# Rebalancing the opening chunk of both feed-forward passes: RMS statistics shared between ScalarE and VectorE, token forms moved earlier, gate and product steps re-timed

A Trainium2 kernel in raw Bass, reviewed for correctness before it was run.

## The reference

~~~python
import jax, jax.numpy as jnp
from jax import lax
import numpy as np
D_MODEL = 2048
BATCH = 1
SEQ = 256
DEPTH = 1
RMS_EPS = 1e-6
ROPE_THETA = 10000.0
MIX_WIDTH = D_MODEL
HG_WIDTH = MIX_WIDTH // 2
HG_DK = 128
HG_DV = 128
HG_HEADS = HG_WIDTH // HG_DV
HG_CHUNK = 64
NSA_WIDTH = MIX_WIDTH - HG_WIDTH
NSA_DH = 64
NSA_HEADS = NSA_WIDTH // NSA_DH
NSA_KV = 2
NSA_REP = NSA_HEADS // NSA_KV
CMP_LEN = 32
CMP_STRIDE = 16
CMP_HIDDEN = 256
SEL_LEN = 64
SEL_TOP = 16
WINDOW = 512
Q_BLOCK = 128
MEM_LEN = 256
X_HEADS = 4
X_DH = 128
D_FF = ((8 * D_MODEL // 3) + 255) // 256 * 256
IN_SIZES = (HG_HEADS * HG_DK, HG_HEADS * HG_DK, HG_WIDTH, HG_WIDTH,
            NSA_WIDTH,
            NSA_KV * NSA_DH, NSA_KV * NSA_DH,
            NSA_KV * NSA_DH, NSA_KV * NSA_DH,
            NSA_KV * NSA_DH, NSA_KV * NSA_DH,
            NSA_HEADS * 3)
D_IN = sum(IN_SIZES)
kernel_name = "hybrid_hgrn2_nsa_macaron_layer"
def rmsnorm(x, w):
    xf = x.astype(jnp.float32)
    y = xf * lax.rsqrt(jnp.mean(xf * xf, axis=-1, keepdims=True) + RMS_EPS)
    return (y * w.astype(jnp.float32)).astype(x.dtype)
def swiglu(h, w_gate, w_up, w_down):
    return (jax.nn.silu(h @ w_gate) * (h @ w_up)) @ w_down
def rope(t, positions):
    half = t.shape[-1] // 2
    inv = ROPE_THETA ** (-jnp.arange(half, dtype=jnp.float32) / half)
    ang = positions.astype(jnp.float32)[..., None] * inv
    cos, sin = jnp.cos(ang)[:, :, None, :], jnp.sin(ang)[:, :, None, :]
    tf = t.astype(jnp.float32)
    t1, t2 = tf[..., :half], tf[..., half:]
    return jnp.concatenate([t1 * cos - t2 * sin, t2 * cos + t1 * sin], axis=-1).astype(t.dtype)
def masked_softmax(s, mask):
    s = jnp.where(mask, s.astype(jnp.float32), -jnp.inf)
    m = jnp.max(s, axis=-1, keepdims=True)
    m = jnp.where(jnp.isfinite(m), m, 0.0)
    e = jnp.where(mask, jnp.exp(s - m), 0.0)
    return e / jnp.maximum(jnp.sum(e, axis=-1, keepdims=True), 1e-30)
def hgrn2_mix(q, f_logit, i, g, lb, norm_w):
    B, S = q.shape[:2]
    nc = S // HG_CHUNK
    lb = lb.reshape(HG_HEADS, HG_DK)
    f = lb + (1.0 - lb) * jax.nn.sigmoid(f_logit.astype(jnp.float32))
    logf = jnp.log(f)
    k = 1.0 - f
    def chunks(t, d):
        return t.astype(jnp.float32).reshape(B, nc, HG_CHUNK, HG_HEADS, d).transpose(1, 0, 3, 2, 4)
    causal = jnp.tril(jnp.ones((HG_CHUNK, HG_CHUNK), dtype=bool))[:, :, None]
    def step(state, inp):
        qc, kc, lfc, vc = inp
        b = jnp.cumsum(lfc, axis=2)
        o_inter = jnp.einsum('bhck,bhkv->bhcv', qc * jnp.exp(b), state)
        diff = b[:, :, :, None, :] - b[:, :, None, :, :]
        decay = jnp.exp(jnp.where(causal, diff, -jnp.inf))
        att = jnp.einsum('bhtk,bhsk,bhtsk->bhts', qc, kc, decay)
        o_intra = jnp.einsum('bhts,bhsv->bhtv', att, vc)
        b_last = b[:, :, -1:, :]
        new_state = jnp.exp(b_last[:, :, 0, :])[..., None] * state + \
            jnp.einsum('bhsk,bhsv->bhkv', kc * jnp.exp(b_last - b), vc)
        return new_state, o_inter + o_intra
    state0 = jnp.zeros((B, HG_HEADS, HG_DK, HG_DV), jnp.float32)
    _, o = lax.scan(step, state0, (chunks(q, HG_DK), chunks(k, HG_DK), chunks(logf, HG_DK), chunks(i, HG_DV)))
    o = o.transpose(1, 0, 3, 2, 4).reshape(B, S, HG_HEADS, HG_DV)
    o = o * lax.rsqrt(jnp.mean(o * o, axis=-1, keepdims=True) + RMS_EPS)
    o = o.reshape(B, S, HG_WIDTH) * norm_w.astype(jnp.float32) * jax.nn.silu(g.astype(jnp.float32))
    return o.astype(q.dtype)
def nsa_mix(q, kc_tok, vc_tok, ks, vs, kw, vw, gate_logits, pe, ck_w1, ck_w2, cv_w1, cv_w2):
    B, S = q.shape[:2]
    G, R, dh = NSA_KV, NSA_REP, NSA_DH
    scale = dh ** -0.5
    n_cmp = (S - CMP_LEN) // CMP_STRIDE + 1
    n_sel = S // SEL_LEN
    n_top = min(SEL_TOP, n_sel)
    n_qb = S // Q_BLOCK
    cidx = jnp.arange(n_cmp)[:, None] * CMP_STRIDE + jnp.arange(CMP_LEN)[None, :]
    def compress(tok, w1, w2):
        blocks = tok[:, cidx] + pe[None, None, :, None, :]
        blocks = blocks.transpose(0, 1, 3, 2, 4).reshape(B, n_cmp, G, CMP_LEN * dh)
        return (jax.nn.silu(blocks @ w1) @ w2).transpose(0, 2, 1, 3)
    kc = compress(kc_tok, ck_w1, ck_w2)
    vc = compress(vc_tok, cv_w1, cv_w2)
    c_start = jnp.arange(n_cmp) * CMP_STRIDE
    cmp_end = c_start + CMP_LEN - 1
    s_start = jnp.arange(n_sel) * SEL_LEN
    overlap = jnp.clip(jnp.minimum(c_start[:, None] + CMP_LEN, s_start[None, :] + SEL_LEN)
                       - jnp.maximum(c_start[:, None], s_start[None, :]), 0, None).astype(jnp.float32) / CMP_LEN
    to_bg = lambda t: t.transpose(0, 2, 1, 3)
    ksb = to_bg(ks).reshape(B, G, n_sel, SEL_LEN, dh)
    vsb = to_bg(vs).reshape(B, G, n_sel, SEL_LEN, dh)
    kw_pad = jnp.pad(to_bg(kw), ((0, 0), (0, 0), (WINDOW, 0), (0, 0)))
    vw_pad = jnp.pad(to_bg(vw), ((0, 0), (0, 0), (WINDOW, 0), (0, 0)))
    qg = q.reshape(B, S, G, R, dh).transpose(0, 2, 3, 1, 4)
    bidx = jnp.arange(B)[:, None, None, None]
    gidx = jnp.arange(G)[None, :, None, None]
    blk_ids = jnp.arange(n_sel)
    def block(qb_i):
        q0 = qb_i * Q_BLOCK
        qb = lax.dynamic_slice_in_dim(qg, q0, Q_BLOCK, axis=3)
        tpos = q0 + jnp.arange(Q_BLOCK)
        s_c = jnp.einsum('bgrqd,bgnd->bgrqn', qb, kc) * scale
        p_c = masked_softmax(s_c, cmp_end[None, :] <= tpos[:, None])
        o_c = jnp.einsum('bgrqn,bgnd->bgrqd', p_c.astype(vc.dtype), vc)
        imp = jnp.einsum('bgrqn,nj->bgqj', p_c, overlap)
        cur = tpos // SEL_LEN
        forced = (blk_ids[None, :] == 0) | (blk_ids[None, :] == cur[:, None]) | (blk_ids[None, :] == cur[:, None] - 1)
        future = blk_ids[None, :] > cur[:, None]
        score = jnp.where(forced, jnp.inf, jnp.where(future, -jnp.inf, imp))
        _, sel = lax.top_k(score, n_top)
        k_sel = ksb[bidx, gidx, sel]
        v_sel = vsb[bidx, gidx, sel].reshape(B, G, Q_BLOCK, n_top * SEL_LEN, dh)
        tok = sel[..., None] * SEL_LEN + jnp.arange(SEL_LEN)
        mask_s = (tok <= tpos[None, None, :, None, None]).reshape(B, G, 1, Q_BLOCK, n_top * SEL_LEN)
        s_s = jnp.einsum('bgrqd,bgqntd->bgrqnt', qb, k_sel).reshape(B, G, R, Q_BLOCK, n_top * SEL_LEN) * scale
        p_s = masked_softmax(s_s, mask_s)
        o_s = jnp.einsum('bgrqm,bgqmd->bgrqd', p_s.astype(v_sel.dtype), v_sel)
        kwb = lax.dynamic_slice_in_dim(kw_pad, q0, Q_BLOCK + WINDOW, axis=2)
        vwb = lax.dynamic_slice_in_dim(vw_pad, q0, Q_BLOCK + WINDOW, axis=2)
        kpos = q0 - WINDOW + jnp.arange(Q_BLOCK + WINDOW)
        dpos = tpos[:, None] - kpos[None, :]
        mask_w = (dpos >= 0) & (dpos < WINDOW) & (kpos[None, :] >= 0)
        s_w = jnp.einsum('bgrqd,bgkd->bgrqk', qb, kwb) * scale
        p_w = masked_softmax(s_w, mask_w)
        o_w = jnp.einsum('bgrqk,bgkd->bgrqd', p_w.astype(vwb.dtype), vwb)
        return jnp.stack([o_c, o_s, o_w], axis=0)
    outs = lax.map(block, jnp.arange(n_qb))
    outs = outs.transpose(1, 2, 0, 5, 3, 4, 6).reshape(3, B, S, NSA_HEADS, dh)
    gates = jax.nn.sigmoid(gate_logits.reshape(B, S, NSA_HEADS, 3)).transpose(3, 0, 1, 2)[..., None]
    o = jnp.sum(gates.astype(outs.dtype) * outs, axis=0)
    return o.reshape(B, S, NSA_WIDTH)
def mem_cross_attn(h, m, wq, wk, wv, wo):
    B, S, _ = h.shape
    M = m.shape[1]
    q = (h @ wq).reshape(B, S, X_HEADS, X_DH)
    k = (m @ wk).reshape(B, M, X_HEADS, X_DH)
    v = (m @ wv).reshape(B, M, X_HEADS, X_DH)
    s = jnp.einsum('bshd,bmhd->bhsm', q, k) * (X_DH ** -0.5)
    p = jax.nn.softmax(s.astype(jnp.float32), axis=-1).astype(v.dtype)
    o = jnp.einsum('bhsm,bmhd->bshd', p, v).reshape(B, S, X_HEADS * X_DH)
    return o @ wo
def setup_inputs(seed: int = 0) -> dict:
    key = jax.random.key(seed)
    k = jax.random.split(key, 30)
    f32 = jnp.float32
    L = DEPTH
    def w(kk, shape, fan_in):
        return jax.random.normal(kk, shape, f32) * fan_in ** -0.5
    def gain(kk, shape):
        return 1.0 + 0.01 * jax.random.normal(kk, shape, f32)
    x = jax.random.normal(k[0], (BATCH, SEQ, D_MODEL), f32)
    mem = jax.random.normal(k[1], (BATCH, MEM_LEN, D_MODEL), f32)
    positions = (jax.random.randint(k[2], (BATCH, 1), 0, 1024, dtype=jnp.int32)
                 + jnp.arange(SEQ, dtype=jnp.int32)[None, :]).astype(jnp.int32)
    return {
        'x': x, 'mem': mem, 'positions': positions,
        'ffn1_norm': gain(k[3], (L, D_MODEL)),
        'ffn1_w_gate': w(k[4], (L, D_MODEL, D_FF), D_MODEL),
        'ffn1_w_up': w(k[5], (L, D_MODEL, D_FF), D_MODEL),
        'ffn1_w_down': w(k[6], (L, D_FF, D_MODEL), D_FF),
        'mix_norm': gain(k[7], (L, D_MODEL)),
        'w_in': w(k[8], (L, D_MODEL, D_IN), D_MODEL),
        'hgrn_lb_logits': 0.5 * jax.random.normal(k[9], (L + 1, HG_HEADS * HG_DK), f32),
        'hgrn_out_norm': gain(k[10], (L, HG_WIDTH)),
        'nsa_cmp_pe': 0.1 * jax.random.normal(k[11], (L, CMP_LEN, NSA_DH), f32),
        'nsa_cmp_k_w1': w(k[12], (L, CMP_LEN * NSA_DH, CMP_HIDDEN), CMP_LEN * NSA_DH),
        'nsa_cmp_k_w2': w(k[13], (L, CMP_HIDDEN, NSA_DH), CMP_HIDDEN),
        'nsa_cmp_v_w1': w(k[14], (L, CMP_LEN * NSA_DH, CMP_HIDDEN), CMP_LEN * NSA_DH),
        'nsa_cmp_v_w2': w(k[15], (L, CMP_HIDDEN, NSA_DH), CMP_HIDDEN),
        'w_out': w(k[16], (L, MIX_WIDTH, D_MODEL), MIX_WIDTH),
        'xattn_norm': gain(k[17], (L, D_MODEL)),
        'mem_norm': gain(k[18], (L, D_MODEL)),
        'xattn_wq': w(k[19], (L, D_MODEL, X_HEADS * X_DH), D_MODEL),
        'xattn_wk': w(k[20], (L, D_MODEL, X_HEADS * X_DH), D_MODEL),
        'xattn_wv': w(k[21], (L, D_MODEL, X_HEADS * X_DH), D_MODEL),
        'xattn_wo': w(k[22], (L, X_HEADS * X_DH, D_MODEL), X_HEADS * X_DH),
        'ffn2_norm': gain(k[23], (L, D_MODEL)),
        'ffn2_w_gate': w(k[24], (L, D_MODEL, D_FF), D_MODEL),
        'ffn2_w_up': w(k[25], (L, D_MODEL, D_FF), D_MODEL),
        'ffn2_w_down': w(k[26], (L, D_FF, D_MODEL), D_FF),
        'final_norm': gain(k[27], (D_MODEL,)),
    }
def reference(x, mem, positions, ffn1_norm, ffn1_w_gate, ffn1_w_up, ffn1_w_down, mix_norm, w_in,
              hgrn_lb_logits, hgrn_out_norm, nsa_cmp_pe, nsa_cmp_k_w1, nsa_cmp_k_w2, nsa_cmp_v_w1,
              nsa_cmp_v_w2, w_out, xattn_norm, mem_norm, xattn_wq, xattn_wk, xattn_wv, xattn_wo,
              ffn2_norm, ffn2_w_gate, ffn2_w_up, ffn2_w_down, final_norm):
    B, S, _ = x.shape
    lb_all = jnp.cumsum(jax.nn.softmax(hgrn_lb_logits.astype(jnp.float32), axis=0), axis=0)
    split_at = [int(v) for v in np.cumsum(IN_SIZES)[:-1]]
    kv_heads = lambda t: t.reshape(B, S, NSA_KV, NSA_DH)
    for l in range(DEPTH):
        x = x + 0.5 * swiglu(rmsnorm(x, ffn1_norm[l]), ffn1_w_gate[l], ffn1_w_up[l], ffn1_w_down[l])
        h = rmsnorm(x, mix_norm[l])
        hq, hf, hi, hg, nq, nkc, nvc, nks, nvs, nkw, nvw, ngate = jnp.split(h @ w_in[l], split_at, axis=-1)
        o_hg = hgrn2_mix(hq.reshape(B, S, HG_HEADS, HG_DK), hf.reshape(B, S, HG_HEADS, HG_DK),
                         hi.reshape(B, S, HG_HEADS, HG_DV), hg, lb_all[l], hgrn_out_norm[l])
        o_nsa = nsa_mix(rope(nq.reshape(B, S, NSA_HEADS, NSA_DH), positions),
                        rope(kv_heads(nkc), positions), kv_heads(nvc),
                        rope(kv_heads(nks), positions), kv_heads(nvs),
                        rope(kv_heads(nkw), positions), kv_heads(nvw), ngate,
                        nsa_cmp_pe[l], nsa_cmp_k_w1[l], nsa_cmp_k_w2[l], nsa_cmp_v_w1[l], nsa_cmp_v_w2[l])
        x = x + jnp.concatenate([o_hg, o_nsa], axis=-1) @ w_out[l]
        x = x + mem_cross_attn(rmsnorm(x, xattn_norm[l]), rmsnorm(mem, mem_norm[l]),
                               xattn_wq[l], xattn_wk[l], xattn_wv[l], xattn_wo[l])
        x = x + 0.5 * swiglu(rmsnorm(x, ffn2_norm[l]), ffn2_w_gate[l], ffn2_w_up[l], ffn2_w_down[l])
    return rmsnorm(x, final_norm)
_drawn_inputs = setup_inputs
def setup_inputs(seed=0):
    import zlib
    import numpy as np
    out = dict(_drawn_inputs(seed))
    spreads = {}
    factors = {'ffn1_norm': 8.0,
     'mix_norm': 6.747,
     'hgrn_out_norm': 25.608,
     'nsa_cmp_pe': 10.021,
     'xattn_norm': 23.284,
     'mem_norm': 24.875,
     'ffn2_norm': 61.256,
     'final_norm': 31.838}
    for name, (base, spread) in spreads.items():
        noise = np.random.default_rng([zlib.crc32(name.encode()), seed]).standard_normal(out[name].shape)
        drawn = base * np.exp(spread * noise) if base else spread * noise
        out[name] = __import__('jax').numpy.asarray(drawn.astype(out[name].dtype))
    for name, factor in factors.items():
        out[name] = (out[name] * factor).astype(out[name].dtype)
    return out
~~~

## The kernel before

This version passed the check below.

Parts that the change does not touch are left out, as marked.

~~~python
from contextlib import ExitStack
import concourse.bass as bass
from concourse import mybir
P = 128
F32 = mybir.dt.float32
F32R = mybir.dt.float32r
I32 = mybir.dt.int32
U8 = mybir.dt.uint8
ALU = mybir.AluOpType
ACT = mybir.ActivationFunctionType
AX_X = mybir.AxisListType.X
D = 2048
SEQ = 256
NT = SEQ // P
MEM = 256
EPS = 1e-6
D_FF = 5632
HG_HEADS, HG_D = 8, 128
HG_W = HG_HEADS * HG_D
NSA_HEADS, NSA_KV, DH = 16, 2, 64
REP = NSA_HEADS // NSA_KV
CMP_LEN, CMP_STRIDE, CMP_HIDDEN = 32, 16, 256
N_CMP = (SEQ - CMP_LEN) // CMP_STRIDE + 1
CPAD = 16
X_HEADS, X_DH = 4, 128
D_IN = 4 * HG_W + NSA_HEADS * DH + 6 * NSA_KV * DH + NSA_HEADS * 3
C_NSA = 4 * HG_W
C_KV = NSA_HEADS * DH
C_GATE = C_KV + 6 * NSA_KV * DH
W_NSA = C_GATE + NSA_HEADS * 3
W_Z = (W_NSA + 63) // 64 * 64
NEG = -1e30
TWO_PI = 6.283185307179586
PI_A = 6.28125
PI_B = 0.00193500518798828125
PI_C = TWO_PI - PI_A - PI_B
ROUND = 12582912.0
NW = 512
KT_U = 2
SLOTS = 4
KD = D // P
KF = D_FF // P
U_G = KD // KT_U
U_D = KF // KT_U
FF_CHUNKS = D_FF // NW
D_CHUNKS = D // NW
IN_GROUPS = ([(C_NSA + C_KV, NW), (C_NSA + C_KV + NW, D_IN - C_NSA - C_KV - NW),
              (C_NSA, NW), (C_NSA + NW, NW)]
             + [(c, NW) for c in (1024, 1536, 0, 512, 2048, 2560, 3072, 3584)])
PAIRS = ((0, 1), (2, 3), (4, 5))
PAIR_AT = (0, 5, 10)
W_KT = [0] * KD
for _i, _p in enumerate(PAIR_AT):
    W_KT[_p], W_KT[_p + 1] = PAIRS[_i]
_rest = [p for p in range(KD) if p not in PAIR_AT and p - 1 not in PAIR_AT]
for _kt, _p in enumerate(_rest):
    W_KT[_p] = 2 * len(PAIRS) + _kt
U_CH = KD
MID_EV = PAIR_AT[-1]
TURN_H = MID_EV + 1
NP = len(PAIRS)
FORMS_AT = ((4, 5, 10), (7, 8, 10))
U_GU1 = 0
U_DN1 = U_GU1 + 2 * U_G * FF_CHUNKS
U_IN = U_DN1 + U_D * D_CHUNKS
CMP = -1
MID = ([(g, j) for g in range(5) for j in range(U_G)] + [(5, j) for j in range(6)]
       + [(CMP, j) for j in range(U_G)] + [(5, j) for j in range(6, U_G)]
       + [(g, j) for g in range(6, len(IN_GROUPS)) for j in range(U_G)])
OUT_ORDER = ([(n, j) for n in (0, 1) for j in (4, 5)] + [(n, j) for n in (0, 1) for j in (6, 7)]
             + [(n, j) for n in (2, 3) for j in (4, 5, 6, 7)])
OUT_NSA = len(OUT_ORDER)
OUT_COLS = (2, 3, 0, 1)
OUT_ORDER += [(n, j) for n in OUT_COLS for j in range(4)]
U_CMP = U_IN + MID.index((CMP, 0))
U_OUT = U_IN + len(MID)
FILL_ROPE, FILL_ROPED, FILL_Q, FILL_K, FILL_CMP = 1, 2, 2, 2, U_G
FILL_HID, FILL_KV, FILL_SC, FILL_PC = 2, 2, 2, 4
_LEFT = (len(MID) - 4 * U_G - 8 * FILL_ROPE - FILL_ROPED - FILL_Q - FILL_K - FILL_CMP - FILL_HID - FILL_KV - FILL_SC
         - FILL_PC)
SLOTS_U, SLOTS_ALL = 35, 36
ITEM_UNITS = [_LEFT * (i + 1) // SLOTS_U - _LEFT * i // SLOTS_U for i in range(SLOTS_U)]
HG_STEPS = 3 + 2 * 7
HG_FILL = (0, 1, 2, 4, 6, 8, 10, 12, 14, 16)
assert U_IN + 4 * U_G + 8 * FILL_ROPE + FILL_ROPED + FILL_Q + FILL_K == U_CMP
U_MEMK = U_OUT + U_G * D_CHUNKS
U_XQ = U_MEMK + U_G
U_MEMV = U_XQ + U_G
U_XO = U_MEMV + U_G
U_XOG = X_HEADS // KT_U
MEMT_AT = (7, 9, 15)
MEM_SQ = ((0, 14), (0, 15), (1, 10), (1, 11))
X_AT, X_SQ = (6, 8, 9, 10), (5, 6, 7, 8)
X_BACK = (13, 15, 17, 19)
WARM = 16
FIRST = 2
U_GU2 = U_XO + U_XOG * D_CHUNKS
GATE2 = -2
XO_GATE = ((0, 0), (0, 1), (1, 0), (1, 1), (2, 0), (2, 1), (GATE2, 0), (GATE2, 1), (3, 0), (3, 1))
assert len(XO_GATE) == U_XOG * D_CHUNKS + 2
U_DN2 = U_GU2 + 2 * U_G * FF_CHUNKS
U_END = U_DN2 + U_D * D_CHUNKS
B_H1 = 0
B_MIXN = B_H1 + FF_CHUNKS
B_MIX = B_MIXN + 4
B_XAN = B_MIX + 2
B_KX = B_XAN + 4
# ... lines 108 to 110 left out
V_ROWS = 120
C_ACT = 768
N_F1, N_MEM, N_MIX, N_XA, N_F2, N_FIN = range(6)
LEVELS = [1, 2, 4, 8, 16, 32, 64]
CB = 32
N_IN = 5
def layer_program(nc, a, c, out):
    with ExitStack() as ctx:
        def sem(name):
            return ctx.enter_context(nc.semaphore(name))
        arena = ctx.enter_context(nc.sbuf_tensor("arena", [P, 206 * 1024], U8))
# ... lines 122 to 144 left out
        sg = put("silu_gate", [P, NT, NW], F32)
        hb = put("ff_hidden", [P, NT, NW], F32)
        comb = nc.alloc_sbuf_tensor_at("comb", [P, 4, NW], F32, offset=ang_at)
        keep = at[0]
# ... lines 149 to 249 left out
        OX = 40
        MEM_T = 28
        psum = ctx.enter_context(nc.psum_tensor("psum", [P, 8, 512], F32))
# ... lines 253 to 395 left out
        x_save = nc.dram_tensor("x_save", (SEQ, D), F32, kind="Internal").ap()
        @block.sync
        def _(sp):
            def load(u, slot, src, first=False):
                if not first:
                    sp.wait_ge(w_lo_ready, u - (SLOTS - 1))
                sp.dma_start(w_raw[:, slot, :, 0:src.shape[2]], src).then_inc(w_loaded[slot], 16)
            def load_mem(i):
                sp.dma_start(mem_x[i % 2][:], a["mem"][:, i * NW:(i + 1) * NW].rearrange("(t p) n -> p t n", p=P))\
# ... lines 405 to 412 left out
            def gate_up(u0, w, k0):
                for k in range(k0, 2 * U_G):
# ... lines 415 to 425 left out
                    if not k0 and k in X_AT:
                        n = X_AT.index(k)
                        sp.dma_start(x[:, :, n * NW:(n + 1) * NW],
                                     a["x"][:, n * NW:(n + 1) * NW].rearrange("(t p) n -> p t n", p=P))\
                          .then_inc(x_loaded[n], 16)
                with sp.Fori(1, FF_CHUNKS) as ch:
                    for p in range(U_CH):
                        load(u0 + U_CH * ch + p, (u0 + p) % SLOTS, both(w, W_KT[p], ch))
            def down(u0, w, b_h, src):
                for n in range(D_CHUNKS):
                    for j in range(U_D):
                        u = u0 + U_D * n + j
                        if n == 0 and j in X_BACK:
# ... lines 439 to 443 left out
                            sp.dma_start(x[:, :, i * NW:(i + 1) * NW],
                                         src[:, i * NW:(i + 1) * NW].rearrange("(t p) n -> p t n", p=P))\
                              .then_inc(x_loaded[i], 16)
                        if u == U_DN1 + 10:
                            sp.wait_ge(unit_done, U_DN1)
# ... lines 449 to 461 left out
            for i, (g, j) in enumerate(MID):
                if i == 2 * U_G:
                    sp.wait_ge(z_ready, 1)
                    sp.dma_start(lvl_f32[:], c["lvl_mask"]).then_inc(mask_loaded, 16)
                src = cols(a["cw1"], j, 0, NW) if g == CMP else cols(a["w_in"], j, *IN_GROUPS[g])
                load(U_IN + i, (U_IN + i) % SLOTS, src)
            for i, (n, j) in enumerate(OUT_ORDER):
                u = U_OUT + i
# ... lines 470 to 485 left out
            for t in range(NT):
# ... lines 487 to 492 left out
                sp.wait_ge(out_ready, 2 * t + 2)
                sp.dma_start(out[rows, D - NW:], hb[:, t, :]).then_inc(stored, 16)
            sp.wait_ge(stored, 16 * 6)
        @block.scalar
        def _(act):
            chain = [0]
            def link(ins):
                chain[0] += 1
                ins.then_inc(act_step, 1)
                act.wait_ge(act_step, chain[0])
            def split(u, slot, turn_no, first=False):
                act.wait_ge(w_loaded[slot], 16 * turn_no)
                if not first:
                    act.wait_ge(unit_done, u - (SLOTS - 1))
                nc.scalar.activation(w_hi[:, slot], w_raw[:, slot], ACT.Copy).then_inc(w_hi_ready, 1)
            def step(u):
                if u + SLOTS < U_END:
                    split(u + SLOTS, u % SLOTS, u // SLOTS + 2)
            mid = [0]
            def fill(n):
                for _ in range(n):
                    step(U_IN + mid[0])
                    mid[0] += 1
            def take(b, pos, dst, kt, scale=None, junk=None):
                act.wait_ge(turned, b + 1)
                if scale is None:
                    nc.scalar.activation(dst[:, kt:kt + 4, :] if isinstance(kt, int) else dst[:, bass.ts(kt[0], 4), :],
                                         turn[pos], ACT.Copy).then_inc(turn_hi, 1)
                    return
                for j in range(4):
                    last = nc.scalar.activation(dst[:, kt + j, :], turn[pos][:, j, :], ACT.Copy,
                                                scale=vec[:, scale + j:scale + j + 1])
                last.then_inc(turn_hi, 1)
            def squares(src, norm, n):
                for t in range(NT):
                    last = nc.scalar.activation(sg[:, t, :], src[:, t, n * NW:(n + 1) * NW], ACT.Square,
                                                accum_out=ss[:, norm, t, n:n + 1])
                last.then_inc(sq_done, 1)
                sq[0] += 1
                act.wait_ge(sq_done, sq[0])
            sq = [0]
            def root(norm):
                act.wait_ge(var_ready, norm + 1)
                nc.scalar.activation(std[:, norm, :], var[:, norm, :], ACT.Sqrt).then_inc(std_ready, 1)
            def load_table(i):
                if i == 0:
                    act.dma_start(pos_i[:], a["pos"].rearrange("(t p) -> p t", p=P), allow_slow_non_contiguous=True)\
                       .then_inc(const_loaded, 16)
                elif i < 6:
                    dst, name = ((inv_f, "inv_f"), (causal, "causal"), (cmp_add, "cmp_add"), (cmp_mul, "cmp_mul"),
                                 (diag_blk, "diag_blk"))[i - 1]
                    act.dma_start(dst[:], c[name]).then_inc(const_loaded, 16)
                else:
                    act.dma_start(w2[:, i - 6], a[("kw2", "vw2")[i - 6]].rearrange("(k p) n -> p k n", p=P))\
                       .then_inc(const_loaded, 16)
            def split_cols(dst, kt, src, k0, scale, done, count=4):
                for j in range(count):
                    last = nc.scalar.activation(dst[:, kt + j, :], src[:, k0 + j, :], ACT.Copy,
                                                scale=vec[:, scale + j:scale + j + 1])
                last.then_inc(done, 1)
            def split_x(j):
                act.wait_ge(xt_loaded[j], 16)
# ... lines 555 to 558 left out
            def mem_squares(n):
                act.wait_ge(mem_loaded[n % 2], 16 * (n // 2 + 1))
                for t in range(NT):
                    last = nc.scalar.activation(sg[:, t, :], mem_x[n % 2][:, t, :], ACT.Square,
                                                accum_out=ss[:, N_MEM, t, n:n + 1])
                last.then_inc(mem_sq, 1)
                act.wait_ge(mem_sq, n + 1)
            act.wait_ge(warm, 1)
            nc.scalar.activation(std[:, N_F1, :], std[:, N_F1, :], ACT.Copy)
            act.wait_ge(vec_loaded, 16)
            for j in range(FIRST):
# ... lines 570 to 583 left out
            for j in range(FIRST, SLOTS):
                split_x(j)
                split(j, j, 1, first=True)
            def split_ahead(u0, ch, p, wide, opening=False):
                u, slot = u0 + U_CH * ch + p + SLOTS, (u0 + p) % SLOTS
                turn_no = (u0 + p) // SLOTS + 2 + U_CH // SLOTS * ch
                q = (p + SLOTS) % U_CH
                i = PAIR_AT.index(q) if q in PAIR_AT else PAIR_AT.index(q - 1) if q - 1 in PAIR_AT else None
                if not wide or i is None:
                    split(u, slot, turn_no)
                    return
                n_pair = (NP * (FF_CHUNKS - 1) if u0 else 0) + NP * ch + (1 - NP if p + SLOTS < U_CH else 1) + i
                if q in PAIR_AT:
                    act.wait_ge(t1_ready, n_pair)
                    split(u, slot, turn_no)
                    return
                act.wait_ge(t_ready, n_pair)
                nc.scalar.activation(t_hi[:], t_f32[:], ACT.Copy).then_inc(t_hi_ready, 1)
                split(u, slot, turn_no)
            def ffn_up(u0, norm, b_h, b_x3, s_x3, base_c, base_x):
                base_p = FF_CHUNKS - 1 if u0 else 0
                def opening():
                    for k in range(2 if base_c else 0, 2 * U_G):
                        if k == 4 and b_x3 is not None:
                            take(b_x3, 0, xT_hi, 12, s_x3 + 12)
                        if not base_c and k < U_G - SLOTS:
                            split_x(SLOTS + k)
                        split_ahead(u0, 0, k, k + SLOTS >= U_CH, True)
                        if k in FORMS_AT[u0 > 0]:
                            i = FORMS_AT[u0 > 0].index(k)
                            act.wait_ge(s_f32_ready, NP * (u0 > 0) + i + 1)
                            nc.scalar.activation(s_hi[i][:], s_f32[i][:], ACT.Copy).then_inc(s_hi_ready, 1)
                        if base_c and k in (2, 3, 5):
                            n = D_CHUNKS - 1 if k == 5 else k - 1
                            act.wait_ge(x_ready, base_x + n + 1)
                            squares(x, norm, n)
                            if k == 5:
                                act.dma_start(x_save.rearrange("(t p) n -> p t n", p=P), x[:]).then_inc(x_saved, 16)
                                root(norm)
                        if not base_c:
                            if k == 10:
                                act.dma_start(ident[:], c["ident"]).then_inc(ident_loaded, 16)
                            if k in X_SQ:
                                act.wait_ge(x_loaded[X_SQ.index(k)], 16)
                                squares(x, N_F1, X_SQ.index(k))
                            if k == 9:
                                root(norm)
                                act.wait_ge(rstd_ready, norm + 1)
                        if k == (U_G - 1 if base_c else U_G + 1):
                            act.wait_ge(unit_done, u0 + U_G)
                            if base_c:
                                act.wait_ge(h_ready, base_c)
                                act.wait_ge(rstd_ready, norm + 1)
                            src = gate2 if base_c else pair[0]
                            for t in range(NT):
                                last = nc.scalar.activation(comb[:, 2 * t, :], src[:, t, :], ACT.Silu,
                                                            scale=rstd[:, norm, t:t + 1])
                            last.then_inc(gate_ready, 1)
                def body(ch, ending):
                    for p in range(U_CH):
                        if p == MID_EV:
                            act.wait_ge(unit_done, u0 + U_CH * ch + MID_EV + 1)
                            act.wait_ge(h_ready, base_c + ch)
                            nc.scalar.activation(comb[:, 0, :], psum[:, 4, :], ACT.Copy).then_inc(p1_copied, 1)
                        split_ahead(u0, ch, p, not (ending and p + SLOTS >= U_CH))
                        if p == TURN_H:
                            take(b_h - 1 + ch, 0, ffT_hi, (ch - 1,))
                    for t in range(NT):
                        act.wait_ge(c_taken, 2 * base_c + 2 * ch + t + 1)
                        last = nc.scalar.activation(comb[:, 2 * t, :], comb[:, 2 * t, :], ACT.Silu,
                                                    scale=rstd[:, norm, t:t + 1])
                    last.then_inc(gate_ready, 1)
                opening()
                with act.Fori(1, FF_CHUNKS - 1) as ch:
                    body(ch, False)
                body(FF_CHUNKS - 1, True)
            def ffn_down(u0, norm, b_h, b_x, s_x, xr):
                for n in range(D_CHUNKS):
                    for k in range(U_D):
                        step(u0 + U_D * n + k)
                        if k == 4:
                            if n == 0:
                                take(b_h + FF_CHUNKS - 1, 0, ffT_hi, KF - 4)
                            elif b_x is not None:
                                take(b_x + n - 1, 0, xT_hi, 4 * (n - 1), s_x + 4 * (n - 1))
                        if b_x is not None:
                            if n == 1 and k < 8:
                                load_table(k)
                            if (n, k) in MEM_SQ:
                                mem_squares(MEM_SQ.index((n, k)))
                            if (n, k) == (1, 14):
                                root(N_MEM)
                            if (n, k) == (2, 10):
                                act.wait_ge(lb_exp, 1)
# ... lines 678 to 682 left out
                    if b_x is None and n == D_CHUNKS - 1:
                        nc.scalar.activation(std[:, norm, :], rstd[:, N_F2, :], ACT.Sqrt)
                        for t in range(NT):
                            act.wait_ge(fin_ready, t + 1)
                            nc.scalar.activation(sg[:, t, :], x[:, t, n * NW:(n + 1) * NW], ACT.Square,
                                                 accum_out=ss[:, norm, t, n:n + 1]).then_inc(fin_sq, 1)
                            act.wait_ge(fin_var, t + 1)
                            nc.scalar.activation(std[:, norm, t:t + 1], var[:, norm, t:t + 1], ACT.Sqrt).then_inc(fin_std, 1)
                            act.wait_ge(fin_rstd, t + 1)
                            nc.scalar.activation(x[:, t, C_ACT:D - NW], x[:, t, C_ACT:D - NW], ACT.Copy,
                                                 scale=rstd[:, norm, t:t + 1]).then_inc(out_scaled, 1)
                        return
                    act.wait_ge(x_ready, xr + n + 1)
                    squares(x, norm, n)
            ffn_up(U_GU1, N_F1, B_H1, None, None, 0, 0)
            ffn_down(U_DN1, N_MIX, B_H1, B_MIXN, V_MIX, 0)
            fill(4)
            take(B_MIXN + 3, 0, xT_hi, 12, V_MIX + 12)
            root(N_MIX)
            fill(4 * U_G - 4)
            act.wait_ge(z_ready, 4)
# ... lines 704 to 922 left out
        def _(dve):
# ... lines 924 to 951 left out
            def take(b, pos, lo, klo, hi, khi, scale=None):
# ... lines 953 to 963 left out
                last.then_inc(turn_lo, 1)
            def variance(norm, sq, done=None):
                dve.wait_ge(done or sq_done, sq)
                link(nc.vector.tensor_reduce(var[:, norm, :], ss[:, norm], AX_X, ALU.add))
                nc.vector.tensor_scalar(var[:, norm, :], var[:, norm, :], 1.0 / D, EPS, ALU.mult, ALU.add)\
                  .then_inc(var_ready, 1)
            def inverse(norm):
                dve.wait_ge(std_ready, norm + 1)
                nc.vector.reciprocal(rstd[:, norm, :], std[:, norm, :]).then_inc(rstd_ready, 1)
                dve.wait_ge(rstd_ready, norm + 1)
            def split_cols(lo, klo, src, k0, hi, khi, scale, done, count=4):
                for j in range(count):
                    last = nc.vector.scalar_tensor_tensor(
# ... lines 977 to 997 left out
            def trig_angles():
# ... lines 999 to 1006 left out
                for part, (src, dst) in zip((PI_A, PI_B, PI_C), ((a0, a1), (a1, a2), (a2, a1))):
                    link(nc.vector.scalar_tensor_tensor(out=dst, in0=a3, scalar=-part, in1=src,
                                                        op0=ALU.mult, op1=ALU.add))
                link(nc.vector.tensor_scalar(a1, a1, 3.14159, -3.14159, ALU.min, ALU.max))
                link(nc.vector.scalar_tensor_tensor(out=a2, in0=a1, scalar=-1.0, in1=a1, op0=ALU.mult, op1=ALU.min))
                nc.vector.tensor_scalar(a2, a2, TWO_PI / 4, None, ALU.add).then_inc(trig_args, 1)
            nc.vector.memset(warm_up[:], 0.0).then_inc(warm_set, 1)
            nc.vector.memset(std[:, N_F1, :], 0.0).then_inc(warm, 1)
            for j in range(FIRST):
                for k in range(KT_U):
# ... lines 1017 to 1034 left out
            def split_ahead(u0, ch, p, wide, opening=False):
                u, slot = u0 + U_CH * ch + p + SLOTS, (u0 + p) % SLOTS
                turn_no = (u0 + p) // SLOTS + 2 + U_CH // SLOTS * ch
                q = (p + SLOTS) % U_CH
                i = PAIR_AT.index(q) if q in PAIR_AT else PAIR_AT.index(q - 1) if q - 1 in PAIR_AT else None
                if not wide or i is None:
                    split(u, slot)
                    return
                n_pair = (NP * (FF_CHUNKS - 1) if u0 else 0) + NP * ch + (1 - NP if p + SLOTS < U_CH else 1) + i
                if q not in PAIR_AT:
                    dve.wait_ge(t_hi_ready, n_pair)
                    nc.vector.tensor_tensor(t_lo[:], t_f32[:], t_hi[:].bitcast(F32), ALU.subtract).then_inc(t_lo_ready, 1)
# ... lines 1047 to 1051 left out
                nc.vector.tensor_tensor(b12, b12, w_raw[:, slot, 0, :], ALU.subtract).then_inc(t1_ready, 1)
                if not opening:
                    dve.wait_ge(unit_done, u0 + U_CH * ch + PAIR_AT[i - 1] + 2)
                dve.wait_ge(w_loaded[next_slot], 16 * ((u0 + p + 1) // SLOTS + 2 + U_CH // SLOTS * ch))
                dve.wait_ge(t1_ready, n_pair)
                nc.vector.tensor_tensor(t_f32[:, 2, :], b22, b12, ALU.subtract).then_inc(t2_ready, 1)
# ... lines 1058 to 1061 left out
                split(u, slot)
            def token_forms(nth, i):
                if nth == 0:
                    dve.wait_ge(xs_lo, i + 1)
                ka, kb = PAIRS[i]
                link(nc.vector.tensor_tensor(s_sum[:].rearrange("p k t s -> p k (t s)"), xT_hi[:, ka:kb + 1, :].bitcast(F32),
                                             xT_lo[:, ka:kb + 1, :].bitcast(F32), ALU.add))
                a11, a21, a12, a22 = (s_sum[:, k, t, :] for k in range(2) for t in range(NT))
                s1, s2, s3, s4 = (s_f32[i][:, n, :] for n in range(4))
                link(nc.vector.tensor_tensor(s1, a21, a22, ALU.add))
                nc.vector.tensor_tensor(s3, a21, a11, ALU.subtract)
                link(nc.vector.tensor_tensor(s2, s1, a11, ALU.subtract))
                nc.vector.tensor_tensor(s4, a12, s2, ALU.subtract).then_inc(s_f32_ready, 1)
            def token_lo(nth, i):
                dve.wait_ge(s_hi_ready, NP * nth + i + 1)
                nc.vector.tensor_tensor(s_lo[i][:], s_f32[i][:], s_hi[i][:].bitcast(F32), ALU.subtract)\
                  .then_inc(s_lo_ready, 1)
            def ffn_up(u0, norm, b_h, b_x3, s_x3, base_c, sq):
                nth = 1 if u0 else 0
                base_e = 3 * (FF_CHUNKS - 1) * nth
                def products(up):
                    for t in range(NT):
                        last = nc.vector.scalar_tensor_tensor(
                            out=comb[:, 2 * t + 1, :], in0=up(t), scalar=rstd[:, norm, t:t + 1],
                            in1=comb[:, 2 * t, :], op0=ALU.mult, op1=ALU.mult)
                    return last
                def opening():
                    for k in range(2 if base_c else 0, 2 * U_G):
                        if k == 4 and b_x3 is not None:
                            take(b_x3, 0, xT_lo, 12, xT_hi, 12, s_x3 + 12)
                        if not base_c and k < U_G - SLOTS:
                            split_x(SLOTS + k)
                        if k == U_CH - 1:
                            dve.wait_ge(unit_done, u0 + U_CH)
                            dve.wait_ge(gate_ready, base_c + 1)
                            if b_h:
                                dve.wait_ge(turned, b_h)
                            last = products(lambda t: pair[1][:, t, :])
                            last.then_inc(h_ready, 1)
                            nc.vector.memset(taken_mark[:], 0.0).then_inc(c_taken, 2)
                        split_ahead(u0, 0, k, k + SLOTS >= U_CH, True)
                        if k - 1 in FORMS_AT[nth]:
                            token_lo(nth, FORMS_AT[nth].index(k - 1))
                        if k in FORMS_AT[nth]:
                            i = FORMS_AT[nth].index(k)
                            if i == NP - 1:
                                dve.wait_ge(sq_done, sq)
                                if base_c:
                                    dve.wait_ge(x_saved, 16)
                            token_forms(nth, i)
                        if k == (5 if base_c else 9):
                            variance(norm, sq)
                            inverse(norm)
                def body(ch, ending):
                    for p in range(U_CH):
                        if p == MID_EV:
                            dve.wait_ge(unit_done, u0 + U_CH * ch + MID_EV + 1)
                            dve.wait_ge(p1_copied, (FF_CHUNKS - 1) * nth + ch)
                            nc.vector.tensor_tensor(comb[:, 2, :], psum[:, 5, :], comb[:, 0, :], ALU.add).then_inc(combined, 1)
                        if p == TURN_H:
                            dve.wait_ge(combined, base_e + 3 * ch - 2)
                            dve.wait_ge(turned, b_h + ch)
                            nc.vector.tensor_tensor(comb[:, 1:3, :], psum[:, 6:8, :],
                                                    comb[:, 2, :].unsqueeze(1).broadcast_to([P, 2, NW]), ALU.add)\
                              .then_inc(combined, 1)
                        if p == U_CH - 2:
                            dve.wait_ge(combined, base_e + 3 * ch)
                            dve.wait_ge(unit_done, u0 + U_CH * ch + U_CH)
                            for t in range(NT):
                                c2 = comb[:, 2 * t:2 * t + 2, :]
                                nc.vector.tensor_tensor(c2, psum[:, 2 * t:2 * t + 2, :], c2, ALU.add).then_inc(c_taken, 1)
                        split_ahead(u0, ch, p, not (ending and p + SLOTS >= U_CH))
                        if p == TURN_H:
                            take(b_h - 1 + ch, 0, ffT_lo, (ch - 1,), ffT_hi, (ch - 1,))
                            dve.wait_ge(combined, base_e + 3 * ch - 1)
                            nc.vector.tensor_tensor(comb[:, 3, :], psum[:, 6, :], comb[:, 2, :], ALU.add).then_inc(combined, 1)
                    dve.wait_ge(gate_ready, base_c + 1 + ch)
                    last = products(lambda t: comb[:, 2 * t + 1, :])
                    last.then_inc(h_ready, 1)
# ... lines 1141 to 1143 left out
                body(FF_CHUNKS - 1, True)
            def residual(src, n, factor):
                for t in range(NT):
                    xc = x[:, t, n * NW:(n + 1) * NW]
                    last = nc.vector.scalar_tensor_tensor(out=xc, in0=src[:, t, :], scalar=factor, in1=xc,
                                                          op0=ALU.mult, op1=ALU.add)
                last.then_inc(x_ready, 1)
            def ffn_down(u0, b_h, b_x, s_x):
                for n in range(D_CHUNKS):
                    for k in range(U_D):
                        step(u0 + U_D * n + k)
                        if k == 4:
                            if n == 0:
                                take(b_h + FF_CHUNKS - 1, 0, ffT_lo, KF - 4, ffT_hi, KF - 4)
                            elif b_x is not None:
                                take(b_x + n - 1, 0, xT_lo, 4 * (n - 1), xT_hi, 4 * (n - 1), s_x + 4 * (n - 1))
                        if b_x is not None:
                            if (n, k) == (1, 14):
                                variance(N_MEM, 4, mem_sq)
                                inverse(N_MEM)
                            if (n, k) == (2, 8):
                                lower_bound_args()
# ... lines 1166 to 1168 left out
                    if b_x is None and n == D_CHUNKS - 1:
                        dve.wait_ge(sq_done, 20 - 1)
                        dve.wait_ge(fn_loaded, 16)
                        dve.wait_ge(x_loaded[n], 48)
                        for t in range(NT):
                            nc.vector.tensor_tensor(x[:, t, 0:D - NW], x[:, t, 0:D - NW], fnorm[:, 0:D - NW], ALU.mult)\
# ... lines 1175 to 1177 left out
                    dve.wait_ge(unit_done, u0 + U_D * (n + 1))
                    dve.wait_ge(x_loaded[n], 32 if u0 == U_DN1 else 48)
                    residual(pair[n % 2] if n else gate2, n, 0.5)
            ffn_up(U_GU1, N_F1, B_H1, None, None, 0, 4)
            ffn_down(U_DN1, B_H1, B_MIXN, V_MIX)
            fill(4)
            take(B_MIXN + 3, 0, xT_lo, 12, xT_hi, 12, V_MIX + 12)
            variance(N_MIX, 8)
            inverse(N_MIX)
            fill(4 * U_G - 4)
            dve.wait_ge(z_ready, 4)
# ... lines 1189 to 1497 left out
            for t in range(NT):
# ... lines 1499 to 1503 left out
                dve.wait_ge(fin_ready, t + 1)
                nc.vector.tensor_tensor(hb[:, t, :], xc, fnorm[:, D - NW:], ALU.mult).then_inc(fin_row, 1)
                dve.wait_ge(fin_sq, t + 1)
                link(nc.vector.tensor_reduce(var[:, N_FIN, t:t + 1], ss[:, N_FIN, t, :], AX_X, ALU.add))
# ... lines 1508 to 1513 left out
                dve.wait_ge(fin_row, t + 1)
                nc.vector.tensor_scalar(hb[:, t, :], hb[:, t, :], r, None, ALU.mult).then_inc(out_ready, 1)
        @block.gpsimd
        def _(pool):
# ... lines 1518 to 1534 left out
        def _(pe):
# ... lines 1536 to 1552 left out
            def half_unit(u, k0, dst, t, last):
# ... lines 1554 to 1561 left out
                if last:
                    mm.then_inc(fin_done, 1)
            def batch(b, pos, src, wait_taken=True):
                if wait_taken:
                    pe.wait_ge(turn_lo, b)
# ... lines 1567 to 1588 left out
            def pair_units(u, slot, i, n_pair, taken):
# ... lines 1590 to 1611 left out
                product(2, *tokens(kb, 1), *made(1), first, False).then_inc(unit_done, 1)
            def ffn_up(u0, b_x, b_h, b_x3, free_b, base_c):
                nth = 1 if u0 else 0
                def opening():
                    for k in range(2 if base_c else 0, 2 * U_G):
# ... lines 1617 to 1629 left out
                        if k == 3 and b_x3 is not None:
                            pe.wait_ge(x_ready, 12)
                            batch(b_x3, 0, x_tiles(3))
                    pe.wait_ge(s_lo_ready, NP * (nth + 1))
                    if base_c:
                        pe.wait_ge(gate_ready, base_c + 1)
                    if b_h:
                        pe.wait_ge(turn_lo, b_h)
                def body(ch):
                    for p in range(U_CH):
# ... lines 1640 to 1647 left out
                        if p == TURN_H:
                            pe.wait_ge(p1_copied, (FF_CHUNKS - 1) * nth + ch)
                            pe.wait_ge(combined, 3 * (FF_CHUNKS - 1) * nth + 3 * ch - 2)
                            pe.wait_ge(h_ready, base_c + ch)
                            batch(b_h - 1 + ch, 0, lambda j, t: comb[:, 2 * t + 1, j * P:(j + 1) * P], False)
                    pe.wait_ge(combined, 3 * (FF_CHUNKS - 1) * nth + 3 * ch)
                    pe.wait_ge(turn_lo, b_h + ch)
                opening()
                with pe.Fori(1, FF_CHUNKS) as ch:
                    body(ch)
            def ffn_down(u0, b_h, b_x, base_c, xr):
                for n in range(D_CHUNKS):
                    for k in range(U_D):
                        if n == 1 and k == 0:
                            pe.wait_ge(h_ready, base_c + FF_CHUNKS)
                        if n >= 3 and k == 0:
                            pe.wait_ge(x_ready, xr + n - 1)
# ... lines 1665 to 1672 left out
                        if k == 3:
                            if n == 0:
                                pe.wait_ge(h_ready, base_c + FF_CHUNKS)
                                batch(b_h + FF_CHUNKS - 1, 0, lambda j, t: comb[:, 2 * t + 1, j * P:(j + 1) * P])
                            elif b_x is not None:
# ... lines 1678 to 2080 left out
def kernel(**inputs):
# ... lines 2082 to 2102 left out
    for name, value in laid.items():
        arrays["in_" + name] = np.ascontiguousarray(value)
        given[name] = nc.dram_tensor("in_" + name, arrays["in_" + name].shape,
                                     mybir.dt.from_np(arrays["in_" + name].dtype), kind="ExternalInput").ap()
    for name, value in constants().items():
        arrays["c_" + name] = value
        tables[name] = nc.dram_tensor("c_" + name, value.shape, mybir.dt.from_np(value.dtype),
                                      kind="ExternalInput").ap()
    out = nc.dram_tensor("out", (SEQ, D), F32, kind="ExternalOutput").ap()
# ... lines 2112 to 2115 left out
~~~

## The change

The opening chunk of the first feed-forward pass is limited by ScalarE and by round trips between ScalarE and VectorE. The change gives the squares of token tile 1 to VectorE (`scalar_tensor_tensor` with `accum_out`) and leaves tile 0 on ScalarE. It starts the token forms earlier, with `s_hi` one step and `s_lo` two steps after each form, so that neither engine waits on the other at once. Variance, root, reciprocal, gate and first product are spread over steps so that each finds its operand ready.

~~~diff
--- before.py
+++ after.py
@@ -58,9 +58,9 @@
 U_CH = KD
 MID_EV = PAIR_AT[-1]
 TURN_H = MID_EV + 1
 NP = len(PAIRS)
-FORMS_AT = ((4, 5, 10), (7, 8, 10))
+FORMS_AT = ((3, 4, 9), (5, 7, 9))
 U_GU1 = 0
 U_DN1 = U_GU1 + 2 * U_G * FF_CHUNKS
 U_IN = U_DN1 + U_D * D_CHUNKS
 CMP = -1
@@ -522,10 +522,10 @@
                 for j in range(4):
                     last = nc.scalar.activation(dst[:, kt + j, :], turn[pos][:, j, :], ACT.Copy,
                                                 scale=vec[:, scale + j:scale + j + 1])
                 last.then_inc(turn_hi, 1)
-            def squares(src, norm, n):
-                for t in range(NT):
+            def squares(src, norm, n, tiles=NT):
+                for t in range(tiles):
                     last = nc.scalar.activation(sg[:, t, :], src[:, t, n * NW:(n + 1) * NW], ACT.Square,
                                                 accum_out=ss[:, norm, t, n:n + 1])
                 last.then_inc(sq_done, 1)
                 sq[0] += 1
@@ -607,11 +607,13 @@
                         if k == 4 and b_x3 is not None:
                             take(b_x3, 0, xT_hi, 12, s_x3 + 12)
                         if not base_c and k < U_G - SLOTS:
                             split_x(SLOTS + k)
+                        if not base_c and k == 9:
+                            root(norm)
                         split_ahead(u0, 0, k, k + SLOTS >= U_CH, True)
-                        if k in FORMS_AT[u0 > 0]:
-                            i = FORMS_AT[u0 > 0].index(k)
+                        if k - 1 in FORMS_AT[u0 > 0]:
+                            i = FORMS_AT[u0 > 0].index(k - 1)
                             act.wait_ge(s_f32_ready, NP * (u0 > 0) + i + 1)
                             nc.scalar.activation(s_hi[i][:], s_f32[i][:], ACT.Copy).then_inc(s_hi_ready, 1)
                         if base_c and k in (2, 3, 5):
                             n = D_CHUNKS - 1 if k == 5 else k - 1
@@ -624,17 +626,14 @@
                             if k == 10:
                                 act.dma_start(ident[:], c["ident"]).then_inc(ident_loaded, 16)
                             if k in X_SQ:
                                 act.wait_ge(x_loaded[X_SQ.index(k)], 16)
-                                squares(x, N_F1, X_SQ.index(k))
-                            if k == 9:
-                                root(norm)
-                                act.wait_ge(rstd_ready, norm + 1)
-                        if k == (U_G - 1 if base_c else U_G + 1):
+                                squares(x, N_F1, X_SQ.index(k), 1)
+                        if k == (U_G - 1 if base_c else U_G + 2):
                             act.wait_ge(unit_done, u0 + U_G)
                             if base_c:
                                 act.wait_ge(h_ready, base_c)
-                                act.wait_ge(rstd_ready, norm + 1)
+                            act.wait_ge(rstd_ready, norm + 1)
                             src = gate2 if base_c else pair[0]
                             for t in range(NT):
                                 last = nc.scalar.activation(comb[:, 2 * t, :], src[:, t, :], ACT.Silu,
                                                             scale=rstd[:, norm, t:t + 1])
@@ -1090,27 +1089,38 @@
                         if k == 4 and b_x3 is not None:
                             take(b_x3, 0, xT_lo, 12, xT_hi, 12, s_x3 + 12)
                         if not base_c and k < U_G - SLOTS:
                             split_x(SLOTS + k)
-                        if k == U_CH - 1:
+                        if not base_c and k == 9:
+                            variance(norm, sq)
+                        if not base_c and k == 10:
+                            inverse(norm)
+                        if k == U_CH - 2:
                             dve.wait_ge(unit_done, u0 + U_CH)
                             dve.wait_ge(gate_ready, base_c + 1)
                             if b_h:
                                 dve.wait_ge(turned, b_h)
                             last = products(lambda t: pair[1][:, t, :])
                             last.then_inc(h_ready, 1)
                             nc.vector.memset(taken_mark[:], 0.0).then_inc(c_taken, 2)
                         split_ahead(u0, 0, k, k + SLOTS >= U_CH, True)
-                        if k - 1 in FORMS_AT[nth]:
-                            token_lo(nth, FORMS_AT[nth].index(k - 1))
+                        if k - 2 in FORMS_AT[nth]:
+                            token_lo(nth, FORMS_AT[nth].index(k - 2))
+                        if not base_c and k in X_SQ:
+                            n = X_SQ.index(k)
+                            dve.wait_ge(x_loaded[n], 16)
+                            link(nc.vector.scalar_tensor_tensor(
+                                out=hb[:, 0, :], in0=x[:, 1, n * NW:(n + 1) * NW], scalar=1.0,
+                                in1=x[:, 1, n * NW:(n + 1) * NW], op0=ALU.mult, op1=ALU.mult,
+                                accum_out=ss[:, N_F1, 1, n:n + 1]))
                         if k in FORMS_AT[nth]:
                             i = FORMS_AT[nth].index(k)
                             if i == NP - 1:
                                 dve.wait_ge(sq_done, sq)
                                 if base_c:
                                     dve.wait_ge(x_saved, 16)
                             token_forms(nth, i)
-                        if k == (5 if base_c else 9):
+                        if base_c and k == 5:
                             variance(norm, sq)
                             inverse(norm)
                 def body(ch, ending):
                     for p in range(U_CH):
~~~

## The check

The check is the build for the chip, then a run in the instruction-level simulator with its race detector on. The run must end, and the outputs must be finite and agree with the reference within bounds. The ways it can end:

A. it passes
B. a data race: two accesses to the same memory (SBUF, PSUM or DRAM) that nothing orders, a PSUM bank conflict among them
C. a semaphore race: a wait that different increments can meet, or an increment or clear that is not ordered with a wait and can change what the wait sees
D. deadlock or hang: instructions wait on each other for ever, whether the build finds the cycle, the simulator stops, or the run times out
E. NaN or inf turns up in an output or on the way
F. wrong values: finite, but they differ from the reference by more than the check allows
G. a read of memory that was never written or still holds another tile's data, or an access out of bounds
H. the build refuses the kernel: no space, an operand or instruction that the hardware rules do not allow, or a check of the builder such as low-precision accumulation
I. the chip stops the program with an error

## The review, before the run

Constants: `U_G`=8, `U_CH`=16, `NP`=3, `X_SQ`=(5,6,7,8). `FORMS_AT` is now (3,4,9) for FFN1 and (5,7,9) for FFN2.

**Deadlock, FFN1.**
- VectorE runs forms 0, 1, 2 at k=3, 4, 9. ScalarE writes `s_hi` at k=4, 5, 10. VectorE runs `token_lo` at k=5, 6, 11. Each wait points to an earlier step of the other engine.
- Variance (VectorE k=9) needs `sq_done` 4, which ScalarE gives at k=8.
- `root` (ScalarE k=9) precedes split 13 and needs `var_ready`, which VectorE issues before its own split 13.
- `inverse` is at VectorE k=10, and the gate waits for `rstd_ready` at ScalarE k=10. This is acyclic.

**Deadlock, FFN2.** Forms at 5, 7, 9, `s_hi` at 6, 8, 10 and `token_lo` at 7, 9, 11 are acyclic. Products at k=14 wait for `unit_done` u0+16. Unit 15 was split at k=11, so PE can finish it.

**Counts.** `squares(..., 1)` still gives one `sq_done` per chunk, so `sq`=4 holds. `s_f32_ready`, `s_hi_ready` and `s_lo_ready` still reach 3 and 6. `c_taken` still gains 2 in the opening. The four new links are outside any `Fori`.

**PSUM.** The FFN1 gate now follows `s_hi` 2 on ScalarE, so `s_hi_ready` 3 no longer implies that banks of `pair[0]` were read. One path that remains is `gate_ready`, products, then the `taken_mark` memset raising `c_taken`. `pair_units(..., taken)` appears to wait for it, but its body is not shown.

**x and ss.**
- VectorE waits `x_loaded[n]` 16 before reading x, and each square is linked.
- Form 2, guarded by `sq_done` and `x_saved` as if it reuses x, comes after all four squares.
- `ss` columns are disjoint between engines.

**hb as junk.** Each write is linked. Apart from the new squares, no visible opening code names `hb`, but the allocation map is partly hidden.

**FFN2 form 0 before variance.** It reads xT tiles 0 and 1. Split u0+9 implies `unit_done` u0+6, so PE has already used those tiles and their takes are finished. `sg` is likely not shared with form 0.

**s_sum, the doubtful place.** `s_sum` is one buffer, rewritten by the first instruction of every `token_forms`. The last instruction of a form, `tensor_tensor(s4, a12, s2, ...)`, reads `a12` from `s_sum`. It only increments `s_f32_ready`; it is not linked.
- Before: forms at 4 and 5, `token_lo(0)` at k=5 ahead of form 1. Its `wait_ge(s_hi_ready, 1)` closed the loop from s4 through ScalarE back to VectorE.
- FFN2 now: `token_lo(0)` at k=7 precedes form 1 at k=7, and `token_lo(1)` at k=9 precedes form 2. Both are covered.
- FFN1 now: form 0 ends at k=3 and form 1 starts at k=4, while `token_lo(0)` is at k=5.
- Between the two forms stands split 8. Its `w_hi_ready` 9 comes from ScalarE before `s_hi` 0 and rests on `unit_done` 5 and on w_lo of unit 4, all independent of form 0.
- `xs_lo` 2 was met earlier.

No semaphore therefore orders s4's read of `s_sum` before form 1's write; only VectorE program order does. The Trainium skill's VectorE: DVE Perf Modes page says the drain between instructions does not make a same-engine read-after-write safe. It does not name write-after-read, and in-order streaming probably makes this one harmless on silicon.

What matters is whether the detector accepts program order. The kernel waits after every `squares` although only junk in `sg` is rewritten, and the new squares link every `hb` write. That suggests same-engine overlaps are checked. No visible write-after-read goes without a wait to show otherwise.

**Numerics and build.** fp32 square sums are equivalent if `accum_out` of `scalar_tensor_tensor` adds along the row. Its two inputs are the same address, so quadrants agree.

Least trust: `s_sum` between FFN1 forms 0 and 1.

A 0.40, B 0.48, C 0.02, D 0.03, E 0.01, F 0.03, G 0.01, H 0.02, I 0.00

Forecast: B

## The result

The version failed with a data race.

~~~text
RaceCondition: Single-core race (core 0)
WRITE(s_sum_61) without proper synchronization with prior op READ(s_sum_61) which is DVE instruction #33, but this WRITE is only synchronized with DVE instructions through #32.
Prior Instruction I-3376 : DVE TensorTensor wait:S[dve_step]>=3 out=[dt.float32@s_f32_0_65_set+384:[[512, 128], [1, 128]]] in=[dt.float32@s_sum_61_set+256:[[512, 128], [1, 128]], dt.float32@s_f32_0_65_set+128:[[512, 128], [1, 128]]] op=AluOpType.subtract  update:S[s_f32_ready]++1
Current Instruction I-3380 : DVE TensorTensor wait:S[xs_lo]>=2 out=[dt.float32@s_sum_61_set:[[512, 128], [1, 512]]] in=[dt.float32@xT_hi_53_set+512:[[4096, 128], [1, 512]], dt.float32@xT_lo_54_set+512:[[4096, 128], [1, 512]]] op=AluOpType.add  update:S[dve_step]++1
~~~

## The repair

A later version passed the same check. Against the failing version:

~~~diff
--- before.py
+++ after.py
@@ -1056,18 +1056,20 @@
                 nc.vector.tensor_tensor(t_f32[:, 2, :], b22, b12, ALU.subtract).then_inc(t2_ready, 1)
                 dve.wait_ge(t2_ready, n_pair)
                 nc.vector.tensor_tensor(t_f32[:, 0:2, :], w_raw[:, slot:slot + 2, 0, :],
                                         t_f32[:, 2, :].unsqueeze(1).broadcast_to([P, 2, NW]), ALU.subtract)\
                   .then_inc(t_ready, 1)
                 split(u, slot)
             def token_forms(nth, i):
                 if nth == 0:
                     dve.wait_ge(xs_lo, i + 1)
+                if i:
+                    dve.wait_ge(s_f32_ready, NP * nth + i)
                 ka, kb = PAIRS[i]
                 link(nc.vector.tensor_tensor(s_sum[:].rearrange("p k t s -> p k (t s)"), xT_hi[:, ka:kb + 1, :].bitcast(F32),
                                              xT_lo[:, ka:kb + 1, :].bitcast(F32), ALU.add))
                 a11, a21, a12, a22 = (s_sum[:, k, t, :] for k in range(2) for t in range(NT))
                 s1, s2, s3, s4 = (s_f32[i][:, n, :] for n in range(4))
                 link(nc.vector.tensor_tensor(s1, a21, a22, ALU.add))
                 nc.vector.tensor_tensor(s3, a21, a11, ALU.subtract)
                 link(nc.vector.tensor_tensor(s2, s1, a11, ALU.subtract))
                 nc.vector.tensor_tensor(s4, a12, s2, ALU.subtract).then_inc(s_f32_ready, 1)
~~~

## Why

**The buffer.** `s_sum` is a single buffer that every call of `token_forms` reuses. The first instruction of a call rewrites it, as the sum of `xT_hi` and `xT_lo` for one pair of k-tiles. The last instruction, `nc.vector.tensor_tensor(s4, a12, s2, ALU.subtract)`, still reads a quarter of it. By the unpacking order, `a12` is k-tile 1 of the pair at token tile 0, so it starts at element 256.

The s4 instruction is not wrapped in `link`. It only carries `.then_inc(s_f32_ready, 1)`, so VectorE does not itself wait for it to finish.

**The order before the change.** `FORMS_AT[0]` was (4, 5, 10), and the low parts ran one step after each form.
- At k=5 VectorE ran `token_lo(0)` first and form 1 second.
- `token_lo(0)` waits for `s_hi_ready` 1, and ScalarE raises that only after waiting for `s_f32_ready` 1.
- s4 of form 0 had therefore completed before form 1 wrote `s_sum`. The ordering was a side effect of a wait meant for `s_lo`.

**The order after the change.** `FORMS_AT[0]` is (3, 4, 9), and `if k - 2 in FORMS_AT[nth]:` delays the low parts by two steps.
- Form 0 runs at k=3 and form 1 at k=4. `token_lo(0)` runs only at k=5.
- Between the two forms stands `split_ahead` at k=4. There q = 8 and `wide` is false, so it is a plain `split(u, slot)` of weights.
- No visible wait between the forms depends on s4 of form 0.

**The message.** The read writes `s_f32_0` at +384 from `s_sum` at +256: this is s4 of form 0. Its wait `dve_step` >= 3 matches the three links of that form (the sum, s1 and s2). The write reads `xT_hi` at +512, which is k-tile 2, and waits for `xs_lo` >= 2: this is the first instruction of form 1. "only synchronized with DVE instructions through #32" against a read that is #33 fits coverage that ends at s2, one instruction short of s4.

**The repair.** Two lines remove the race:

~~~python
if i:
    dve.wait_ge(s_f32_ready, NP * nth + i)
~~~

For form 1 of the first pass this waits for `s_f32_ready` 1, which s4 of form 0 raises on completion. It is a cure and does more than silence the check, because the write now follows the completion of the read. It cannot block: the increment belongs to an instruction that VectorE issued earlier.

At the other places the wait repeats an order that already held.
- Form 2 of the first pass, at k=9, follows `token_lo(1)` at k=6.
- In the second pass, with (5, 7, 9), `token_lo(0)` comes before form 1 at k=7, and `token_lo(1)` before form 2 at k=9.
- Form 0 of the second pass has no new wait. It follows `token_lo(2)` of the first pass at k=11.

The repair leaves the schedule as the change set it: the moved squares, variance, root, gate and products are untouched. The repaired version passed, so none of them fails this check.

The evidence does not settle what values the unordered version would have produced, since the race stopped the run.

## On a chip

Nothing shown settles whether a chip would be harmed. The Trainium skill's page "VectorE: DVE Perf Modes" reports stale data for a same-engine read after a write without a semaphore, says one intervening Vector op removes it, and gives no measurement for a write after a read. Here the code also places a `split` call between the read and the write, so damage looks unlikely, but the order rests on engine timing and on no semaphore.

## The review in hindsight

The review was right and named the exact pair. The deciding step was "FFN1 now: form 0 ends at k=3 and form 1 starts at k=4, while `token_lo(0)` is at k=5." It had first found which wait used to order s4's read before the next write, then checked whether that wait still came before the rewrite under each new schedule. It correctly cleared forms 1 and 2 of the second pass by the same test. It also followed the `split` between the two forms back to its sources and found nothing that depends on form 0.

The open point was whether the checker accepts program order on one engine. The review inferred from the existing waits, such as the one after every `squares`, that it does not, and the run confirmed this. No real flaw in the reasoning shows.

## What to carry to other kernels

When a change moves steps of a software pipeline apart, list for every scratch buffer with a single copy its last reader and next writer, and find the wait that ordered them before. That wait may serve another purpose, as `token_lo`'s wait on `s_hi_ready` did here, and a later step number can carry it past the rewrite. In this run the checker reported a write after a read on VectorE that no wait ordered, although program order did. Here a wait by the writer on the semaphore that the last reader already increments, at the count which that reader's own increment reaches, closed the gap. Elsewhere, check that the count can be met only after that read and that no other reader is still outstanding.
